# A change to a kernel

A Trainium2 kernel in Tile. Each change is traced through the code before it is run; then its result is given, and at the end why.

## The inputs

From the reference program:

~~~python
D_MODEL = 1024
BATCH = 1
SEQ = 1024
DEPTH = 2
N_MIXERS = 2
CONV_EXPAND = 2
CONV_WIDTH = D_MODEL * CONV_EXPAND
CONV_K = 3
HEAD_DIM = 64
HEADS_PER_GROUP = D_MODEL // HEAD_DIM
DILATED_GROUPS = ((128, 1), (512, 4), (2048, 16))
N_GROUPS = len(DILATED_GROUPS)
ATTN_WIDTH = HEADS_PER_GROUP * HEAD_DIM
QKV_COLS = N_GROUPS * 3 * ATTN_WIDTH
BLOCK = 128
N_BUCKETS = 32
MAX_DISTANCE = 2048
EPS = 1e-6
N_CONV_LAYERS = (DEPTH + 1) // 2
N_ATTN_LAYERS = DEPTH // 2
kernel_name = "hybrid_shortconv_dilated_attn_trunk"
_drawn_inputs = setup_inputs
def setup_inputs(seed: int = 0) -> dict:
    key = jax.random.key(seed)
    ks = jax.random.split(key, 12)
    f32 = jnp.float32
    nc, na = N_CONV_LAYERS, N_ATTN_LAYERS
    x = jax.random.normal(ks[0], (BATCH, SEQ, D_MODEL), f32)
    conv_norm = 1.0 + 0.1 * jax.random.normal(ks[1], (nc, D_MODEL), f32)
    conv_w_in = jax.random.normal(ks[2], (nc, D_MODEL, 4 * CONV_WIDTH), f32) * D_MODEL ** -0.5
    conv_w = jax.random.normal(ks[3], (nc, CONV_K, CONV_WIDTH), f32) * CONV_K ** -0.5
    conv_w_out = jax.random.normal(ks[4], (nc, CONV_WIDTH, D_MODEL), f32) * CONV_WIDTH ** -0.5
    attn_norm = 1.0 + 0.1 * jax.random.normal(ks[5], (na, D_MODEL), f32)
    attn_w_in = jax.random.normal(ks[6], (na, D_MODEL, QKV_COLS + ATTN_WIDTH), f32) * D_MODEL ** -0.5
    attn_q_gain = 1.0 + 0.1 * jax.random.normal(ks[7], (na, N_GROUPS, HEAD_DIM), f32)
    attn_k_gain = 1.0 + 0.1 * jax.random.normal(ks[8], (na, N_GROUPS, HEAD_DIM), f32)
    attn_w_out = jax.random.normal(ks[9], (na, ATTN_WIDTH, D_MODEL), f32) * ATTN_WIDTH ** -0.5
    rel_bias = 0.5 * jax.random.normal(ks[10], (N_BUCKETS, N_GROUPS * HEADS_PER_GROUP), f32)
    return {"x": x, "conv_norm": conv_norm, "conv_w_in": conv_w_in, "conv_w": conv_w,
            "conv_w_out": conv_w_out, "attn_norm": attn_norm, "attn_w_in": attn_w_in,
            "attn_q_gain": attn_q_gain, "attn_k_gain": attn_k_gain, "attn_w_out": attn_w_out,
            "rel_bias": rel_bias}
def setup_inputs(seed=0):
    import zlib
    import numpy as np
    out = dict(_drawn_inputs(seed))
    spreads = {}
    factors = {'attn_norm': 4.017, 'attn_q_gain': 8.0, 'attn_k_gain': 8.0}
    for name, (base, spread) in spreads.items():
        noise = np.random.default_rng([zlib.crc32(name.encode()), seed]).standard_normal(out[name].shape)
        drawn = base * np.exp(spread * noise) if base else spread * noise
        out[name] = __import__('jax').numpy.asarray(drawn.astype(out[name].dtype))
    for name, factor in factors.items():
        out[name] = (out[name] * factor).astype(out[name].dtype)
    return out
~~~

## The kernel

This version passes the check below. Parts that the changes do not touch are left out, as marked.

~~~python
import math
from contextlib import ExitStack
import numpy as np
import concourse.bass as bass
import concourse.tile as tile
from concourse import mybir
from concourse._compat import with_exitstack
F32 = mybir.dt.float32
F32R = mybir.dt.float32r
I32 = mybir.dt.int32
AF = mybir.ActivationFunctionType
OP = mybir.AluOpType
AX = mybir.AxisListType
PSUM = bass.MemoryType.PSUM
DRAM = bass.MemoryType.DRAM
P = 128
D = 1024
S = 1024
KT = D // P
HALF = 512
PAD = 64
E = 2048
NE = E // P
H = 16
HP = H // 2
G = 3
EPS = 1e-6
NEG = -1.0e30
@with_exitstack
def trunk(ctx: ExitStack, tc: tile.TileContext, a, out):
    nc = tc.nc
    consts = ctx.enter_context(tc.tile_pool(name="consts", bufs=1))
    dram = ctx.enter_context(tc.tile_pool(name="dram", bufs=1, space=DRAM))
    even = ctx.enter_context(tc.tile_pool(name="even", bufs=1, side="right"))
    nc.gpsimd.memset(even.tile([P, 8], F32, name="even"), 0.0)
    later = []
    def const(name, shape):
        t = consts.tile(shape, F32, name=name)
        later.append((t, name))
        return t
    def load_consts():
        for t, name in later:
            nc.sync.dma_start(t, a[name])
    def raw_row(src):
        raw = wp.tile([P, 1024], F32, name="wraw", tag="wraw", bufs=2)
        nc.sync.dma_start(raw, src)
        return raw
    def rsqrt(pool, src, n, name, y=None):
        if y is None:
            y = pool.tile([P, n], F32, name=name, tag=name)
        t = pool.tile([P, n], F32, name=name + "t", tag=name + "t")
        nc.vector.tensor_scalar(y.bitcast(I32), src.bitcast(I32), -0.5, 1597463007.0, op0=OP.mult, op1=OP.add)
        for _ in range(3):
            nc.vector.tensor_tensor(t, y, y, op=OP.mult)
            nc.vector.scalar_tensor_tensor(t, t, -0.5, src, op0=OP.mult, op1=OP.mult)
            nc.vector.scalar_tensor_tensor(y, t, 1.5, y, op0=OP.add, op1=OP.mult)
        return y
    g1 = consts.tile([P, KT], F32, name="conv_norm")
    nc.sync.dma_start(g1, a["conv_norm"])
    ident = const("ident", [P, P])
# ... lines 61 to 64 left out
    ng1 = consts.tile([P, KT], F32, name="ng1")
    ng2 = consts.tile([P, KT], F32, name="ng2")
    nc.vector.tensor_scalar(ng1, g1, -1.0, None, op0=OP.mult)
    ones = consts.tile([P, 1], F32, name="ones")
    nc.gpsimd.memset(ones, 1.0)
    ms2 = consts.tile([P, 8], F32, name="ms2")
    rtok = consts.tile([P, 8], F32, name="rtok")
    er2 = consts.tile([P, 32], F32, name="er2")
    sqacc = consts.tile([P, S], F32, name="sqacc")
    def mean_square(pool, acc, ps, n, view):
        for j in range(n):
            nc.tensor.matmul(ps[:, j:j + 1], view(acc, j), ones, start=True, stop=True)
    def stats(hf, pool, tmp):
        h4 = slice(4 * hf, 4 * hf + 4)
        ps = pool.tile([P, HALF], F32, name="st", tag="st")
        mean_square(tmp, sqacc, ps, 4, lambda t, j: t[:, hf * HALF + j * P:hf * HALF + (j + 1) * P])
        nc.vector.tensor_scalar(ms2[:, h4], ps[:, :4], 1.0 / D, EPS, op0=OP.mult, op1=OP.add)
        rsqrt(tmp, ms2[:, h4], 4, "rt", rtok[:, h4])
    def spread(hf, src, pool):
        cs = slice(hf * HALF, hf * HALF + HALF)
        pb = pool.tile([P, HALF], F32, name="st", tag="st")
        for j in range(4):
            b = hf * 4 + j
            nc.tensor.transpose(pb[:, j * P:(j + 1) * P], src[:, b:b + 1].to_broadcast([P, P]), ident)
        if src is rtok:
            nc.scalar.activation(R1[:, cs], pb, AF.Copy)
        else:
            mt = ftile()
            mc = mt.rearrange("p (c q) -> p c q", q=32)
            nc.vector.transpose(mc, pb.rearrange("p (c q) -> p c q", q=32))
            nc.vector.tensor_scalar(er2[:, hf * 16:(hf + 1) * 16], mc[:, :, 0], 8.0 * EPS, None, op0=OP.mult)
    R1 = sqacc
    x1d = dram.tile([KT, P, S], F32, name="x1d")
    vecd = dram.tile([G, H, 512], F32, name="vecd")
    sk0 = dram.tile([H, P * 385], F32, name="sk0")
    sk1 = dram.tile([H, P * 385], F32, name="sk1")
    sk2 = dram.tile([H, P * 257], F32, name="sk2")
    qkd = dram.tile([HP, G, 2, P, S], F32, name="qkd")
    vd = dram.tile([HP, G, 2, P, HALF], F32, name="vd")
    zd = dram.tile([HP, P, S], F32, name="zd")
    nld = dram.tile([HP, S, 2, 4], F32, name="nld")
    fd = dram.tile([HP, G, 2, S], F32, name="fd")
    ydc = dram.tile([2, NE, P, HALF], F32, name="ydc")
    def half(hf):
        return slice(hf * HALF, hf * HALF + HALF)
    def blk(t, g, b):
        if g == 0:
            return t[:, b * P:(b + 1) * P]
        if g == 1:
            return t.rearrange("p (n s c) -> p c n s", n=2, c=4)[:, b // 2, b % 2]
        return t[:, b * P:(b + 1) * P]
    with tc.tile_pool(name="wq", bufs=1) as wq, tc.tile_pool(name="sle", bufs=1) as sle, \
            tc.tile_pool(name="sl", bufs=1) as sl, \
            tc.tile_pool(name="fp", bufs=1, side="right") as fp, \
            tc.tile_pool(name="pp", bufs=3, space=PSUM) as pp, tc.tile_pool(name="cps", bufs=4, space=PSUM) as cps, tc.tile_pool(name="cst", bufs=1, space=PSUM) as cst:
        R2 = sqacc
        B, X = {}, {}
        def block(slot):
            pool = sle if slot in "ef" else sl
            return pool.tile([P, 4, 2, HALF], F32R, name="blk" + slot, tag="blk" + slot)
        def ftile():
            t = fp.tile([P, HALF], F32, name="f", tag="f", bufs=12)
            return t
        def gtile():
            t = cp.tile([P, HALF], F32, name="g", tag="g", bufs=3)
            return t
        def raw_w(src, parts=1):
            t = wq.tile([P, 1024], F32, name="wr", tag="wr", bufs=2)
            for c in range(parts):
                cs = slice(c * 1024 // parts, (c + 1) * 1024 // parts)
                nc.sync.dma_start(t[:, cs], src[:, cs])
            return t
        def split_w(src):
            t = wq.tile([P, 2, HALF], F32R, name="ws", tag="ws", bufs=8)
            nc.scalar.activation(t[:, 0], src, AF.Copy)
            nc.vector.tensor_tensor(t[:, 1], src, t[:, 0].bitcast(F32), op=OP.subtract)
            return t
# ... lines 142 to 159 left out
        def square(hf, kt):
            cs = slice(hf * HALF, hf * HALF + HALF)
            xt = X[hf, kt]
            if kt == 0:
                nc.scalar.activation(sqacc[:, cs], xt, AF.Square)
            else:
                nc.scalar.activation(xt, xt, AF.Square)
                nc.vector.tensor_tensor(sqacc[:, cs], sqacc[:, cs], xt, op=OP.add)
        def mixed(T):
            def x_tile(hf, kt):
                t = ftile()
                nc.sync.dma_start(t, a["x"][hf, kt])
                return t
            def put(n, i, t):
                if i == 0:
                    T[n] = block(" dcef"[n])
                nc.scalar.activation(T[n][:, i, 0], t, AF.Copy)
                nc.vector.tensor_tensor(T[n][:, i, 1], t, T[n][:, i, 0].bitcast(F32), op=OP.subtract)
# ... lines 178 to 194 left out
        def row_stats(hf):
            cs = slice(hf * HALF, hf * HALF + HALF)
            ps = cst.tile([P, HALF], F32, name="st", tag="st")
            mean_square(cp, sqacc, ps, 4, lambda t, j: t[:, hf * HALF + j * P:hf * HALF + (j + 1) * P])
            ms = cp.tile([P, 4], F32, name="ms", tag="ms")
            nc.vector.tensor_scalar(ms, ps[:, :4], 1.0 / D, EPS, op0=OP.mult, op1=OP.add)
            rts[hf] = rsqrt(cp, ms, 4, "rt")
        def row_spread(hf):
            cs = slice(hf * HALF, hf * HALF + HALF)
            rt = rts[hf]
            pb = cst.tile([P, HALF], F32, name="st", tag="st")
            for j in range(4):
                nc.tensor.transpose(pb[:, j * P:(j + 1) * P], rt[:, j:j + 1].to_broadcast([P, P]), ident)
            nc.scalar.activation(R[:, cs], pb, AF.Copy)
            nc.scalar.activation(R2[:, cs], R[:, cs], AF.Square)
        def tables(v):
# ... lines 211 to 215 left out
            def use():
                pv = cst.tile([P, HALF], F32, name="st", tag="st")
                nc.tensor.matmul(pv[:H], rel[:, v * H:(v + 1) * H], oh, start=True, stop=True)
                vs = ftile()[:H]
                nc.scalar.activation(vs, pv[:H], AF.Copy)
                nc.gpsimd.dma_start(vecd[v], vs)
            return use
        def skew(v, h0):
            sk, w = ((sk0, 384), (sk1, 384), (sk2, 256))[v]
            tc.keep_in_program_order(
                nc.gpsimd.dma_start(sk[h0:h0 + 4].rearrange("h (i m) -> i h m", m=w + 1)[:, :, :w],
                                    vecd[v, h0:h0 + 4][None, :, :w].to_broadcast([P, 4, w])))
        def prepare(s1_, s2_):
# ... lines 229 to 231 left out
            def mix(x, y, op):
                t = wq.tile([P, HALF], F32, name="sr", tag="sr", bufs=3)
                nc.gpsimd.tensor_tensor(t, x, y, op=op)
                return t
# ... lines 236 to 252 left out
            yield w
        def product(ps, w, b, new, end):
            for k in range(4):
                ws = slice(k * P, k * P + P)
                nc.tensor.matmul(ps, w[:, 0, ws], b[:, k, 0], start=new and k == 0, stop=False,
                                 skip_group_check=not new)
                nc.tensor.matmul(ps, w[:, 0, ws], b[:, k, 1], start=False, stop=False, skip_group_check=not new)
                nc.tensor.matmul(ps, w[:, 1, ws], b[:, k, 0], start=False, stop=end and k == 3,
                                 skip_group_check=not new)
        def copied(ps):
            t = ftile()
            nc.scalar.activation(t, ps, AF.Copy)
            return t
        def added(ps, m):
            nc.vector.tensor_tensor(m, ps, m, op=OP.add)
            return m
# ... lines 269 to 285 left out
        with tc.tile_pool(name="rp", bufs=1, side="right") as rp, tc.tile_pool(name="cp", bufs=2, side="right") as cp, \
                tc.manual_schedule(engines={mybir.EngineType.PE}):
            R = rp.tile([P, S], F32, name="R")
            rel = cp.tile([33, G * H], F32, name="rel", tag="rel", bufs=1)
            VB, US, TS, SZ = {}, {}, {}, {}
            def vb_of(e):
                if e not in VB:
                    VB[e] = cp.tile([P, 2 + S], F32, name="vb", tag="vb")
                    nc.gpsimd.memset(VB[e][:, 0:2], 0.0)
                return VB[e]
            def gate_z(e, hf, z):
                nc.scalar.activation(z, z, AF.Silu)
                nc.gpsimd.tensor_tensor(z, z, R[:, half(hf)], op=OP.mult)
                SZ[e, hf] = z
            def taps(e, hf):
                t = gtile()
                o, vb = hf * HALF, VB[e]
                nc.scalar.activation(t, vb[:, o:o + HALF], AF.Copy, scale=cw[:, e, 0:1])
                nc.vector.scalar_tensor_tensor(t, vb[:, o + 1:o + 1 + HALF], cw[:, e, 1:2], t, op0=OP.mult, op1=OP.add)
                nc.vector.scalar_tensor_tensor(t, vb[:, o + 2:o + 2 + HALF], cw[:, e, 2:3], t, op0=OP.mult, op1=OP.add)
                TS[e, hf] = t
            def close(e, hf, b):
                t = TS[e, hf]
                nc.vector.tensor_tensor(t, b, t, op=OP.mult)
                nc.gpsimd.tensor_tensor(t, t, SZ[e, hf], op=OP.mult)
                nc.gpsimd.dma_start(ydc[hf, e], t)
            W = {}
            def products(k, hf, pool=cps):
                ps = pool.tile([P, HALF], F32, name="pp", tag="pp")
                for kt in range(KT):
                    w, b = W[k][kt // 4], B[kt // 4, hf]
                    ws = slice(kt % 4 * P, kt % 4 * P + P)
                    nc.tensor.matmul(ps, w[:, 0, ws], b[:, kt % 4, 0], start=(kt == 0), stop=False)
                    nc.tensor.matmul(ps, w[:, 0, ws], b[:, kt % 4, 1], start=False, stop=False)
                    nc.tensor.matmul(ps, w[:, 1, ws], b[:, kt % 4, 0], start=False, stop=(kt == KT - 1))
                return ps
# ... lines 322 to 335 left out
            def plain_w(e, k, parts):
                r = raw_w(a["conv_w_in"][e, k], parts)
                W[k] = [split_w(r[:, :HALF]), split_w(r[:, HALF:])]
# ... lines 339 to 374 left out
            def pair(n, w):
                e, pr = pairs[n]
                v = {}
                def p1():
                    v["x"] = pp.tile([P, HALF], F32, name="pp", tag="pp")
                    product(v["x"], w[1], B[0, 0], True, True)
                    v["m1"] = copied(v["x"])
                def p2():
                    z = cps.tile([P, HALF], F32, name="pp", tag="pp")
                    product(z, w[2], B[1, 0], True, True)
                    c11 = added(z, v["m1"])
                    if pr == 0:
                        nc.gpsimd.tensor_tensor(c11, c11, R2[:, half(0)], op=OP.mult)
                        US[e, 0] = c11
                    else:
                        nc.gpsimd.tensor_tensor(c11, c11, R[:, half(0)], op=OP.mult)
                        gate_z(e, 0, c11)
                def p6():
                    product(v["x"], w[6], T[2], False, True)
                    v["u2"] = copied(v["x"])
                def p5():
                    v["z"] = cps.tile([P, HALF], F32, name="pp", tag="pp")
                    product(v["z"], w[5], T[1], True, True)
                def p7():
                    product(v["x"], w[7], T[3], False, True)
                    v["c22"] = added(v["z"], copied(v["x"]))
                def p4():
                    product(v["x"], w[4], T[4], False, True)
                    if pr == 0:
                        nc.vector.tensor_tensor(vb_of(e)[:, 2:2 + HALF], v["x"], US[e, 0], op=OP.mult)
                        taps(e, 0)
                    else:
                        close(e, 0, v["x"])
                def p3():
                    product(v["z"], w[3], B[1, 1], False, True)
                    c12 = added(v["z"], v["u2"])
                    if pr == 0:
                        nc.gpsimd.tensor_tensor(c12, c12, R2[:, half(1)], op=OP.mult)
                        nc.vector.tensor_tensor(vb_of(e)[:, 2 + HALF:2 + S], v["c22"], c12, op=OP.mult)
                        taps(e, 1)
                    else:
                        nc.gpsimd.tensor_tensor(c12, c12, R[:, half(1)], op=OP.mult)
                        gate_z(e, 1, c12)
                        close(e, 1, v["c22"])
                return {1: p1, 2: p2, 3: p3, 4: p4, 5: p5, 6: p6, 7: p7}
            use = {}
            def between(n, at):
                e, pr = pairs[n]
                if at or pr:
                    return
                if 3 <= e < 6:
                    use.pop(e - 3)()
                if 2 <= e < 5:
                    use[e - 2] = tables(e - 2)
                if e >= 4:
                    skew((e - 4) // 4, 4 * ((e - 4) % 4))
            strassen([[a["conv_w_in"][e, 2 * pr + i] for i in range(2)] for e, pr in pairs], pair, between,
                     lambda: next(mix))
        with tc.tile_pool(name="ev", bufs=1, side="right", reuse_waits="tile") as ev, tc.tile_pool(name="xb", bufs=1, side="right", reuse_waits="tile") as xb, \
                tc.tile_pool(name="sm", bufs=2, side="right", reuse_waits="tile") as sm, \
                tc.manual_schedule(engines={mybir.EngineType.PE}):
            nc.gpsimd.memset(ev.tile([P, PAD], F32, name="even2", tag="even2"), 0.0)
            nc.vector.tensor_scalar(ng2, g2, -1.0, None, op0=OP.mult)
            Y, part = {}, {}
            def parts_of(dst, i, src, scale=None):
                hi, lo = dst[:, i, 0], dst[:, i, 1]
                if scale is None:
                    nc.scalar.activation(hi, src, AF.Copy)
                    nc.vector.tensor_tensor(lo, src, hi.bitcast(F32), op=OP.subtract)
                else:
                    nc.scalar.activation(hi, src, AF.Copy, scale=scale)
                    nc.vector.scalar_tensor_tensor(lo, src, scale, hi.bitcast(F32), op0=OP.mult, op1=OP.subtract)
            def load_y(hf, q):
                Y[hf, q] = block(("abcd", "gabc")[hf][q])
                for i in range(4):
                    y = ftile()
                    nc.sync.dma_start(y, ydc[hf, 4 * q + i])
                    parts_of(Y[hf, q], i, y)
            def out_w(dt, c):
                r = raw_w(a["conv_w_out"][dt, c], 2)
                return [split_w(r[:, :HALF]), split_w(r[:, HALF:])]
            def x1_tile(hf, kt):
                t = ftile()
                nc.sync.dma_start(t, x1d[kt, :, half(hf)])
                return t
            B, T, V1, V3 = {}, {}, {}, {}
            WO, ps = {}, {}
            def chunk(hf, dt, q):
                if q == 0:
                    ps[dt] = pp.tile([P, HALF], F32, name="pp", tag="pp")
                w, b = WO[dt, q // 2][q % 2], Y[hf, q]
                for k in range(4):
                    ws = slice(k * P, k * P + P)
                    nc.tensor.matmul(ps[dt], w[:, 0, ws], b[:, k, 0], start=(q == k == 0), stop=False)
                    nc.tensor.matmul(ps[dt], w[:, 0, ws], b[:, k, 1], start=False, stop=False)
                    nc.tensor.matmul(ps[dt], w[:, 1, ws], b[:, k, 0], start=False, stop=(q == k == 3))
            def row(hf, dt):
# ... lines 472 to 489 left out
                else:
                    if i == 0:
                        T[2] = xb.tile([P, 4, 2, HALF], F32R, name="xb", tag="xb")
# ... lines 493 to 503 left out
            def next_half(q):
                if q == 0:
                    load_y(1, 0)
                    for dt in order[:2]:
                        WO[dt, 0] = out_w(dt, 0)
                else:
                    load_y(1, q)
# ... lines 511 to 546 left out
            def sources(p):
                if p[0] == "qk":
                    return [a["wqk"][p[1], p[2], i] for i in range(2)]
                if p[0] == "v":
                    return [a["wv"][units[p[1] + i]] for i in range(2)]
                return [a["wz"][p[1] + i] for i in range(2)]
            space = {}
            def spare():
                if not space:
                    space["t"] = block("c").rearrange("p a b c -> p (a b c)").bitcast(F32)
                return space["t"]
            def out_tile(which):
                return spare()[:, 2 * S + which * S:3 * S + which * S]
            due = {}
            def pair(n, w):
# ... lines 562 to 564 left out
                def got(col, hf, t, ps=None):
                    cs = half(hf)
                    if kind == "qk":
# ... lines 568 to 570 left out
                        if "st" not in u:
                            u["st"] = sm.tile([P, 2, 32], F32, name="st", tag="st")
                        sq = ftile()
                        nc.scalar.activation(sq, t, AF.Square)
                        nc.vector.tensor_reduce(out=u["st"][:, col, hf * 16:(hf + 1) * 16],
                                                in_=sq.rearrange("p (c q) -> p c q", q=32), op=OP.add, axis=AX.X,
                                                apply_transpose=True)
# ... lines 578 to 593 left out
                def norm():
                    pst = cst.tile([P, HALF], F32, name="st", tag="st")
                    nc.tensor.matmul(pst[:, :64], swap, u["st"].rearrange("p w c -> p (w c)"), start=True, stop=True)
                    ag = sm.tile([P, 2, 32], F32, name="ag", tag="ag", bufs=1)
# ... lines 598 to 621 left out
                def turn(col, q):
                    hp, g = units[p[1] + col]
                    vt = spare()[:, col * S:col * S + S]
                    if q:
                        pv = cps.tile([P, 4, P], F32, name="pp", tag="pp")
                    else:
                        pv = cst.tile([P, 4, P], F32, name="st", tag="st")
# ... lines 629 to 641 left out
                def p1():
                    v["x"] = pp.tile([P, HALF], F32, name="pp", tag="pp")
                    product(v["x"], w[1], B[0, 0], True, True)
                    v["m1"] = copied(v["x"])
                def p2():
                    z = cps.tile([P, HALF], F32, name="pp", tag="pp")
                    product(z, w[2], B[1, 0], True, True)
                    got(0, 0, added(z, v["m1"]))
                def p6():
                    product(v["x"], w[6], T[2], False, True)
                    v["u2"] = copied(v["x"])
                def p5():
                    v["z"] = cps.tile([P, HALF], F32, name="pp", tag="pp")
                    product(v["z"], w[5], T[1], True, True)
                def p7():
                    product(v["x"], w[7], T[3], False, True)
                    got(1, 1, added(v["z"], copied(v["x"])))
                def p4():
                    product(v["x"], w[4], T[4], False, True)
                    got(1, 0, None, v["x"])
                def p3():
                    product(v["z"], w[3], B[1, 1], False, True)
                    got(0, 1, added(v["z"], v["u2"]))
                return {1: p1, 2: p2, 3: p3, 4: p4, 5: p5, 6: p6, 7: p7}
            def between(n, at):
                if 7 * n + at in rest:
                    for f, i in rest[7 * n + at]:
                        f(i)
                if n == 1 and at == 0:
                    stats(1, cst, sm)
                elif n == 1 and at == 4:
                    spread(1, rtok, cst)
                elif n == 1 and at == 6:
                    spread(1, ms2, cst)
                for f in due.pop((n, at), ()):
                    f()
            def third(i):
                if i == 0:
                    T[3] = block("g")
                parts_of(T[3], i, V3[i])
            def fourth(i):
                if i == 0:
                    T[4] = block("a")
                t, kt = x1_tile(0, i + 4), i + 4
                nc.vector.scalar_tensor_tensor(t, t, g2[:, kt:kt + 1], V1[i], op0=OP.mult, op1=OP.subtract)
                parts_of(T[4], i, t)
            def lower(i):
                if i == 0:
                    B[1, 1] = block("b")
                parts_of(B[1, 1], i, x1_tile(1, i + 4), g2[:, i + 4:i + 5])
            rest = {0: [(third, 0), (third, 1)], 1: [(third, 2)], 2: [(third, 3)], 3: [(fourth, 0), (fourth, 1)],
                    4: [(fourth, 2)], 5: [(fourth, 3), (lower, 0)], 6: [(lower, 1), (lower, 2)], 7: [(lower, 3)]}
            strassen([sources(p) for p in pairs], pair, between, lambda: None)
            for n in range(len(pairs), len(pairs) + 2):
                for at in range(7):
                    for f in due.pop((n, at), ()):
                        f()
    wp = ctx.enter_context(tc.tile_pool(name="wp", bufs=4, reuse_waits="tile"))
    with tc.tile_pool(name="sp", bufs=1, space=PSUM) as sp, tc.tile_pool(name="ptp", bufs=2, space=PSUM) as ptp, \
            tc.tile_pool(name="opp", bufs=2, space=PSUM) as opp, tc.tile_pool(name="pp1", bufs=1, space=PSUM) as pp1, \
            tc.tile_pool(name="fbp", bufs=2, reuse_waits="tile") as fbp, \
            tc.tile_pool(name="ap", bufs=2, reuse_waits="tile") as ap, \
            tc.tile_pool(name="sm", bufs=2, reuse_waits="tile") as sm, \
            tc.manual_schedule(engines={getattr(mybir.EngineType, e)
                                        for e in ("PE", "DVE", "Activation", "Pool", "SP")}):
        def parts_tile():
            t = ap.tile([P, 2, S], F32R, name="y2", tag="y2", bufs=7)
            return t
        QK, VS, SZ, y2, part = {}, {}, {}, {}, {}
        acc = [ap.tile([P, S], F32, name="acc", tag=f"acc{dt}", bufs=1) for dt in range(KT)]
        def loads(hp, g):
            QK[hp, g] = [ap.tile([P, S], F32, name="qk", tag="qk", bufs=6) for _ in range(2)]
            for i in range(2):
                nc.sync.dma_start(QK[hp, g][i], qkd[hp, g, i])
            if g == 2:
                SZ[hp] = ap.tile([P, S], F32, name="sz", tag="sz", bufs=2)
                nc.sync.dma_start(SZ[hp], zd[hp])
        def load_v(hp, g):
            VS[hp, g] = ap.tile([P, 8, P], F32, name="V", tag="V", bufs=3)
            for q in range(2):
                nc.sync.dma_start(VS[hp, g][:, 4 * q:4 * q + 4].rearrange("p a b -> p (a b)"), vd[hp, g, q])
        banks = [sp.tile([P, 4, P], F32, name="ps", tag=f"ps{i}") for i in range(3)]
        for t in banks:
            nc.vector.memset(t, 0.0)
        turns = [0]
        def scores():
            turns[0] += 1
            return banks[turns[0] % 3]
        O = {}
        flip = [0]
        def copy(dst, src, s):
            flip[0] += 1
            if s == 0 and flip[0] % 4 == 1:
                nc.vector.tensor_copy(dst, src)
            else:
                nc.scalar.activation(dst, src, AF.Copy)
        def attention(hp, g):
            u = {}
            lo, up = slice(0, 64), slice(64, 128)
            def prefetch():
                bt = []
                sk, w = ((sk0, 384), (sk1, 384), (sk2, 256))[g]
                for s in range(2):
                    b0 = ap.tile([P, 256], F32, name="bt", tag="bt", bufs=6)
                    rows = sk[2 * hp + s, 127:127 + P * w].rearrange("(i m) -> i m", m=w)
                    if g == 2:
                        for hs in (lo, up):
                            nc.sync.dma_start(b0[hs, :64], rows[:64, :64])
                    else:
                        nc.sync.dma_start(b0, rows[:, :256])
                    bt.append(b0)
                u["bt"] = bt
            def begin():
                u["nl"] = sm.tile([P, 8, 4], F32, name="nl", tag="nl", bufs=3)
            def nml(j, s):
                return u["nl"][:, j, s:s + 1], u["nl"][:, j, 2 + s:3 + s]
            def make(js, first):
                c, xs, pts = [], [], []
                def A():
                    if first:
                        begin()
                    q, k = QK[hp, g]
                    ps = [scores() for _ in range(2)]
                    todo = []
                    flat = [t.rearrange("p a b -> p (a b)") for t in ps]
                    for n, j in enumerate(js) if g == 2 else ():
                        for h in range(2):
                            cols = slice((8 * h + j) * 64, (8 * h + j) * 64 + 64)
                            for s, hs in enumerate((lo, up)):
                                nc.tensor.matmul(flat[s][64 * h:64 * h + 64, n * 64:n * 64 + 64], q[hs, cols],
                                                 k[hs, cols], start=True, stop=True)
                        todo.append((slice(n * 64, n * 64 + 64), j, slice(0, 64)))
                        if n % 2 == 0:
                            c.append((n // 2, j, 2 * j, True, True))
                    for n, j in enumerate(js) if g < 2 else ():
                        alone = j == 0 if g == 0 else j < 4
                        x0, nk = 2 * n, 1 if alone else 2
                        b = 2 * (j % 4) + j // 4 if g == 1 else j
                        vb = [b] if alone else [b - 1, b]
                        kv = slice(vb[0] * P, (b + 1) * P)
                        for s, hs in enumerate((lo, up)):
                            out_ = ps[s][:, x0:x0 + nk].rearrange("p a b -> p (a b)")
                            if alone:
                                nc.tensor.matmul(out_, q[hs, b * P:(b + 1) * P], k[hs, kv], start=True, stop=True)
                        if not alone:
                            for h in range(2):
                                for s, hs in enumerate((lo, up)):
                                    nc.tensor.matmul(ps[s][64 * h:64 * h + 64, x0:x0 + 2].rearrange("p a b -> p (a b)")
                                                     [:, 64 * h:64 * h + 192],
                                                     q[hs, b * P + 64 * h:b * P + 64 * h + 64],
                                                     k[hs, kv.start + 64 * h:kv.start + 64 * h + 192],
                                                     start=True, stop=True)
                        todo.append((slice(x0 * P, (x0 + nk) * P), j, slice(0 if nk == 2 else 128, 256)))
                        c.extend((x0 + i, j, vb[i], i == 0, i == nk - 1) for i in range(nk))
                    for s in range(2):
                        xs.append(ap.tile([P, 4, P], F32, name="xs", tag="xs", bufs=6))
                        for cols, j, bs in todo:
                            nm, L = nml(j, s)
                            x = xs[s].rearrange("p a b -> p (a b)")[:, cols]
                            nc.vector.tensor_tensor_reduce(out=x, in0=flat[s][:, cols],
                                                           in1=u["bt"][s][:, bs], op0=OP.add, op1=OP.min, scale=-1.0,
                                                           scalar=3e38, accum_out=nm)
                            nc.scalar.activation(x, x, AF.Exp, bias=nm, scale=-1.0, accum_out=L)
                def B():
                    n = len(c)
                    for s in range(2):
                        pt = ptp.tile([P, 4, P], F32, name="pt", tag="pt")
                        for i in range(n):
                            nc.tensor.transpose(pt[:, i], xs[s][:, c[i][0]], ident)
                        pts.append(ap.tile([P, 4, P], F32, name="pts", tag="pts", bufs=6))
                        copy(pts[s][:, :n], pt[:, :n], s)
                def C():
                    for q in ((0, 1) if g == 2 else (js[0] // 4,)):
                        if js[0] == 0 or (g < 2 and js[0] == 4):
                            u["po", q] = opp.tile([P, HALF], F32, name="po", tag="po")
                    V = VS[hp, g]
                    for i, (x, j, vb, f, l) in enumerate(c):
                        for a in range(2) if g == 2 else ():
                            for s, hs in enumerate((lo, up)):
                                for h in range(2):
                                    rows = slice(64 * h, 64 * h + 64)
                                    nc.tensor.matmul(u["po", h][hs, (vb + a) * 64:(vb + a) * 64 + 64],
                                                     V[rows, vb + a, hs], pts[s][rows, i, 64 * a:64 * a + 64],
                                                     start=True, stop=True)
                        for s, hs in enumerate((lo, up)) if g < 2 else ():
                            po = u["po", j // 4][hs]
                            po = po.rearrange("p (s c) -> p c s", c=4) if g == 1 else \
                                po.rearrange("p (b t) -> p b t", b=4)
                            nc.tensor.matmul(po[:, j % 4], V[:, vb, hs], pts[s][:, i], start=f, stop=l)
                    if js[-1] == 7 or (g < 2 and js[-1] == 3):
                        for q in ((0, 1) if g == 2 else (js[0] // 4,)):
                            finish(q)
                return [A, B, C]
            def finish(q):
                if q == 0:
                    O[hp, g] = ap.tile([P, S], F32, name="o", tag="o", bufs=5)
                if g == 2:
                    nc.vector.tensor_copy(O[hp, g].rearrange("p (i a h r) -> p h r a i", a=2, h=2, r=4)[:, q],
                                          u["po", q].rearrange("p (r a i) -> p r a i", r=4, a=2))
                else:
                    nc.vector.tensor_copy(O[hp, g][:, half(q)], u["po", q])
            def store():
                if g == 2:
                    u["ml"] = sm.tile([P, 8, 2, 4], F32, name="ml", tag="ml", bufs=1)
                    for a, hs in enumerate((lo, up)):
                        nc.gpsimd.dma_start(u["ml"][hs], nld[hp].rearrange("(i a r) g e -> a i r g e", a=2, r=8)[a])
                elif g == 0:
                    nc.gpsimd.dma_start(nld[hp, :, 0].rearrange("(b t) e -> t b e", b=8), u["nl"])
                else:
                    for n in range(2):
                        nc.gpsimd.dma_start(nld[hp, :, 1].rearrange("(n s c) e -> n s c e", n=2, c=4)[n],
                                            u["nl"][:, 4 * n:4 * n + 4])
            def weights():
                ml = u["ml"]
                nm = u["nl"][:, :, 0:2]
                f = sm.tile([P, 8, 3, 2], F32, name="f", tag="f", bufs=1)
                mx = sm.tile([P, 8, 1, 2], F32, name="mx", tag="mx", bufs=1)
                nc.vector.tensor_tensor(mx[:, :, 0], ml[:, :, 0, 0:2], ml[:, :, 1, 0:2], op=OP.min)
                nc.vector.tensor_tensor(mx[:, :, 0], mx[:, :, 0], nm, op=OP.min)
                nc.vector.tensor_tensor(f[:, :, 0:2], mx.to_broadcast([P, 8, 2, 2]), ml[:, :, :, 0:2], op=OP.subtract)
                nc.vector.tensor_tensor(f[:, :, 2], mx[:, :, 0], nm, op=OP.subtract)
                nc.scalar.activation(f, f, AF.Exp)
                u["f"] = f, mx
            def shares():
                ml = u["ml"]
                L = u["nl"][:, :, 2:4]
                f, mx = u["f"]
                den = sm.tile([P, 8, 3, 2], F32, name="den", tag="den", bufs=1)
                fo = u["fo"] = sm.tile([P, 3, 2, 8], F32, name="fo", tag="fo", bufs=1)
                nc.vector.tensor_tensor(den[:, :, 0:2], f[:, :, 0:2], ml[:, :, :, 2:4], op=OP.mult)
                nc.vector.tensor_tensor(den[:, :, 2], f[:, :, 2], L, op=OP.mult)
                nc.vector.tensor_tensor(den[:, :, 0], den[:, :, 0], den[:, :, 1], op=OP.add)
                nc.vector.tensor_tensor(mx[:, :, 0], den[:, :, 0], den[:, :, 2], op=OP.add)
                nc.vector.reciprocal(mx, mx)
                nc.vector.tensor_tensor(fo.rearrange("p w s r -> p r w s"), f, mx.to_broadcast([P, 8, 3, 2]), op=OP.mult)
            def store_shares():
                for a, hs in enumerate((lo, up)):
                    nc.gpsimd.dma_start(fd[hp].rearrange("w s (i a r) -> a i w s r", a=2, r=8)[a], u["fo"][hs])
            def spread(w):
                fb = u["fb", w] = fbp.tile([P, S], F32, name="fb", tag="fb") if w else sqacc
                for s, hs in enumerate((lo, up)):
                    nc.gpsimd.dma_start(fb[hs], fd[hp, w, s][None, :].to_broadcast([64, S]))
            def scale(w):
                nc.vector.tensor_tensor(O[hp, w], O[hp, w], u["fb", w], op=OP.mult)
            def add(w):
                nc.gpsimd.tensor_tensor(O[hp, 1], O[hp, 1], O[hp, w], op=OP.add)
            def gate():
                nc.vector.tensor_tensor(SZ[hp], O[hp, 1], SZ[hp], op=OP.mult)
            def high():
                y2[hp] = parts_tile()
                nc.scalar.activation(y2[hp][:, 0], SZ[hp], AF.Copy)
            def low():
                nc.vector.tensor_tensor(y2[hp][:, 1], SZ[hp], y2[hp][:, 0].bitcast(F32), op=OP.subtract)
            def wide():
                for w in (2, 1, 0):
                    t = u["wide", w] = ap.tile([P, S], F32, name="qk", tag="qk", bufs=6)
                    t = t.rearrange("p (r s d) -> p r s d", r=8, s=2)
                    src = u["fo"][:, w].rearrange("p s r -> p r s")[:, :, :, None].to_broadcast([P, 8, 2, 64])
                    if w == 1:
                        nc.scalar.activation(t, src, AF.Copy)
                    else:
                        nc.vector.tensor_copy(t, src)
            def spread_last(hf):
                for w in (2, 1, 0):
                    fb = u["fb", w] = scores().rearrange("p a b -> p (a b)")
                    mine = ident.rearrange("p (a h i) -> p h a i", a=2, h=2)[:, hf]
                    for r in range(8):
                        nc.tensor.matmul(fb.rearrange("p (i a r) -> p r a i", a=2, r=8)[:, r],
                                         u["wide", w][:, r * P:r * P + P], mine, start=True, stop=True)
            def last(hf, i):
                h, z = half(hf), SZ[hp][:, half(hf)]
                if i == 0:
                    for w in (2, 1, 0):
                        nc.vector.tensor_tensor(O[hp, w][:, h], O[hp, w][:, h], u["fb", w], op=OP.mult)
                elif i == 1:
                    for w in (2, 0):
                        nc.vector.tensor_tensor(O[hp, 1][:, h], O[hp, 1][:, h], O[hp, w][:, h], op=OP.add)
                    nc.vector.tensor_tensor(z, O[hp, 1][:, h], z, op=OP.mult)
                    if hf == 0:
                        y2[hp] = [ap.tile([P, S], F32R, name="qk", tag="qk", bufs=6) for _ in range(2)]
                    nc.scalar.activation(y2[hp][0][:, h], z, AF.Copy)
                else:
                    nc.vector.tensor_tensor(y2[hp][1][:, h], z, y2[hp][0][:, h].bitcast(F32), op=OP.subtract)
            steps = []
            for q in range(2):
                for js in ([[2 * q, 2 * q + 4, 2 * q + 1, 2 * q + 5]] if g == 2 else
                           [[4 * q, 4 * q + 1], [4 * q + 2, 4 * q + 3]]):
                    st = make(js, not steps)
                    steps.append({lag: [f] for lag, f in zip((0, LB, LC), st)})
            end = steps[-1]
            end.setdefault(0 if g == 2 else 1, []).append(store)
            if g == 2:
                if hp == HP - 1:
                    steps[-2][3] = steps[-2].pop(LC)
                    end[3] = end.pop(LC)
                    todo = [(2, shares), (2, wide), (3, lambda: spread_last(0)), (3, lambda: last(0, 0)),
                            (3, lambda: last(0, 1))]
                    ending.update(turn=end.pop(LB)[0], weights=weights, spread=spread_last, last=last)
                else:
                    todo = [(LB, weights), (3, shares), (3, store_shares), (3, lambda: spread(2)),
                            (3, lambda: spread(1)), (3, lambda: spread(0)), (8, lambda: scale(2)),
                            (9, lambda: scale(1)), (9, lambda: add(2)), (10, lambda: scale(0)),
                            (10, lambda: add(0)), (12, gate), (12, high), (13, low)]
                for lag, f in todo:
                    end.setdefault(lag, []).append(f)
            return steps, prefetch
        LB, LC = 2, 4
        LD = 13
        W, ending = {}, {}
        def dense(ps, kts, dt, hf, first, last):
            ws, cs = slice(dt * P, dt * P + P), half(hf)
            for kt in kts:
                whi, wlo = W[kt][:, 0], W[kt][:, 1]
                hi, lo = y2[kt] if kt == HP - 1 else (y2[kt][:, 0], y2[kt][:, 1])
                nc.tensor.matmul(ps, whi[:, ws], hi[:, cs], start=first and kt == kts[0], stop=False)
                nc.tensor.matmul(ps, whi[:, ws], lo[:, cs], start=False, stop=False)
                nc.tensor.matmul(ps, wlo[:, ws], hi[:, cs], start=False, stop=last and kt == kts[-1])
        raws = {}
        def fetch(kt):
            raws[kt] = raw_row(a["wo"][kt])
        def split(kt):
            W[kt] = parts_tile()
            nc.scalar.activation(W[kt][:, 0], raws[kt], AF.Copy)
        def split_low(kt):
            nc.vector.tensor_tensor(W[kt][:, 1], raws[kt], W[kt][:, 0].bitcast(F32), op=OP.subtract)
        def residual(dt, hf):
            nc.sync.dma_start(acc[dt][:, half(hf)], x1d[dt, :, half(hf)])
        def bank(name):
            if name in ("pd", "po"):
                return (pp1 if name == "pd" else opp).tile([P, HALF], F32, name=name, tag=name)
            t = scores() if name == "ps" else ptp.tile([P, 4, P], F32, name=name, tag=name)
            return t.rearrange("p a b -> p (a b)")
        sums = []
        def some(kts, dt, hf, name):
            ps = bank(name)
            dense(ps, kts, dt, hf, True, True)
            sums.append((ps, acc[dt][:, half(hf)]))
        def add_sums():
            while sums:
                ps, x = sums.pop(0)
                nc.vector.tensor_tensor(x, ps, x, op=OP.add)
        steps, at = [], {}
        for un in units:
            st, prefetch = attention(*un)
            at[un] = len(steps), prefetch
            steps += st
        begins, extra = {}, {}
        for un, (k, prefetch) in at.items():
            begins.setdefault(max(-1, k - 6), []).extend([prefetch, lambda un=un: loads(*un)])
        tiles = [(dt, hf) for hf in range(2) for dt in range(KT)]
        def when(k, f, *x):
            begins.setdefault(k, []).append(lambda: f(*x))
        for un, (k, prefetch) in at.items():
            when(max(0, k - 2), load_v, *un)
        for i, (dt, hf) in enumerate(tiles):
            when(6 + 2 * i, residual, dt, hf)
        for r in range(3):
            k0 = at[2 * r + 2, 0][0] + LD
            k = k0
            for i, (dt, hf) in enumerate(tiles):
                late = k >= len(steps)
                name = "pd" if not late else (("pd", "ps"), ("pd", "ps"), ("pd", "pt"), ("pt", "pd"))[
                    min(k - len(steps), 3)][i % 2]
                if i >= 14:
                    name = "po"
                extra.setdefault(k, []).append(lambda r=r, dt=dt, hf=hf, name=name:
                                               some((2 * r, 2 * r + 1), dt, hf, name))
                k += (i % 2 if i < 13 else 0) if late else 1
        for kt in range(KT):
            k = at[kt // 2 * 2 + 2, 0][0] + LD - 4 + kt % 2 if kt < 6 else len(steps) - 5 + kt % 2
            when(k - 4 - kt % 2, fetch, kt)
            when(k, split, kt)
            when(k + 1, split_low, kt)
        when(len(steps), ending["turn"])
        when(len(steps), ending["weights"])
        for f in begins.pop(-1):
            f()
        k = 0
        while k < len(steps) + LC - 1 or any(x >= k for x in extra):
            add_sums()
            for lag in (0, 1, LC, 3, *range(LC + 1, 15), LB):
                for f in steps[k - lag].get(lag, ()) if 0 <= k - lag < len(steps) else ():
                    f()
            for f in extra.get(k, ()):
                f()
            for f in begins.get(k, ()):
                f()
            k += 1
        def close(ps, dt, hf):
            x = acc[dt][:, half(hf)]
            nc.vector.tensor_tensor(x, ps, x, op=OP.add)
            nc.sync.dma_start(out[dt, :, half(hf)], x)
        last = ending["last"]
        add_sums()
        first = [(dt, hf, bank(name)) for (dt, hf), name in zip(tiles, ("pt", "pt", "po", "po", "pd"))]
        for dt, hf, ps in first:
            dense(ps, (6,), dt, hf, True, False)
        ending["spread"](1)
        last(1, 0)
        last(0, 2)
        for dt, hf, ps in first:
            dense(ps, (7,), dt, hf, False, True)
        last(1, 1)
        for dt, hf, ps in first[:2]:
            close(ps, dt, hf)
        last(1, 2)
        for dt, hf, ps in first[2:]:
            close(ps, dt, hf)
        for i, (dt, hf) in enumerate(tiles[5:]):
            ps = bank(("ps", "ps", "ps", "pt", "pt", "po", "po", "pd", "ps", "ps", "ps")[i])
            dense(ps, (6, 7), dt, hf, True, True)
            close(ps, dt, hf)
def t5_bucket(dist):
    d = np.maximum(dist, 1).astype(np.float32)
    large = 16 + (np.log(d / np.float32(16)) / np.float32(math.log(2048 / 16)) * np.float32(16)).astype(np.int32)
    return np.where(dist < 16, dist, np.minimum(large, 31))
def onehots():
    oh = np.zeros((G, 33, 512), np.float32)
    m = np.arange(512)
    n = 127 - m
    for v, (step, dil, ok) in enumerate([
            (255 - m, 1, m < 383),
            (255 - m, 4, m < 383),
            (n, 16, m < 255)]):
        ok = ok & (step >= 0) & (step <= 128)
        row = np.where(ok, t5_bucket(np.clip(step, 0, 128) * dil), 32)
        oh[v, row, m] = 1.0
    return oh
def blocks(w, kt, n):
    k, c = w.shape
    return np.ascontiguousarray(w.reshape(k // (kt * P), kt, P, c // n, n).transpose(3, 0, 2, 1, 4)
                                .reshape(c // n, k // (kt * P), P, kt * n))
def kernel(x, conv_norm, conv_w_in, conv_w, conv_w_out, attn_norm, attn_w_in, attn_q_gain, attn_k_gain, attn_w_out,
# ... lines 1075 to 1086 left out
    arrays = {
# ... lines 1088 to 1097 left out
        "gain": f(np.tile(np.stack([np.asarray(attn_q_gain)[0], np.asarray(attn_k_gain)[0]], 1), (1, 1, 2))
                  .transpose(2, 0, 1)),
        "rel_bias": f(np.asarray(rel_bias)),
        "onehot": onehots(),
        "ident": np.eye(P, dtype=np.float32),
        "swap": sw,
    }
    nc = bacc.Bacc("TRN2", target_bir_lowering=False, num_devices=1)
    args = {n: nc.dram_tensor(f"in_{n}", v.shape, mybir.dt.from_np(v.dtype), kind="ExternalInput").ap()
            for n, v in arrays.items()}
    o = nc.dram_tensor("out_x", (KT, P, S), F32, kind="ExternalOutput").ap()
    with tile.TileContext(nc, schedule_with_timeline_sim=True) as tc:
        trunk(tc, args, o)
    r = run_bass_kernel_spmd(nc, [{f"in_{n}": v for n, v in arrays.items()}], core_ids=[0])
    return f(r.results[0]["out_x"].reshape(D, S).T).reshape(1, S, D)
~~~

## The check

Each version is built for the chip and then run in the instruction-level simulator with its race detector on. The run must end, and the outputs must be finite and agree with the reference within bounds. A version can fail by a data race, a semaphore race, a deadlock, NaN or inf, wrong values, a read of memory that it has not written, or a refusal by the build. The simulator fills memory that was never written with NaN and refuses most reads of bytes that still belong to an earlier tile. Tile gives a tile its slot at its first write; tiles of one tag take their slots in the order in which the code first writes them, while other ready work may be reordered; a deadlock over slots is found when the kernel is built.

## Change 1, to the kernel above

~~~diff
--- before.py
+++ after.py
@@ -756,7 +756,7 @@
             def nml(j, s):
                 return u["nl"][:, j, s:s + 1], u["nl"][:, j, 2 + s:3 + s]
             def make(js, first):
-                c, xs, pts = [], [], []
+                c, xs, pts, exps = [], [], [], []
                 def A():
                     if first:
                         begin()
@@ -798,10 +798,13 @@
                         for cols, j, bs in todo:
                             nm, L = nml(j, s)
                             x = xs[s].rearrange("p a b -> p (a b)")[:, cols]
+                            exps.append((x, nm, L))
                             nc.vector.tensor_tensor_reduce(out=x, in0=flat[s][:, cols],
                                                            in1=u["bt"][s][:, bs], op0=OP.add, op1=OP.min, scale=-1.0,
                                                            scalar=3e38, accum_out=nm)
-                            nc.scalar.activation(x, x, AF.Exp, bias=nm, scale=-1.0, accum_out=L)
+                def E():
+                    for x, nm, L in exps:
+                        nc.scalar.activation(x, x, AF.Exp, bias=nm, scale=-1.0, accum_out=L)
                 def B():
                     n = len(c)
                     for s in range(2):
@@ -831,7 +834,7 @@
                     if js[-1] == 7 or (g < 2 and js[-1] == 3):
                         for q in ((0, 1) if g == 2 else (js[0] // 4,)):
                             finish(q)
-                return [A, B, C]
+                return [A, B, C, E]
             def finish(q):
                 if q == 0:
                     O[hp, g] = ap.tile([P, S], F32, name="o", tag="o", bufs=5)
@@ -901,13 +904,14 @@
                         nc.scalar.activation(t, src, AF.Copy)
                     else:
                         nc.vector.tensor_copy(t, src)
-            def spread_last(hf):
+            def spread_last(hf, a):
+                hs = slice(64 * a + 32 * hf, 64 * a + 32 * hf + 32)
                 for w in (2, 1, 0):
-                    fb = u["fb", w] = scores().rearrange("p a b -> p (a b)")
-                    mine = ident.rearrange("p (a h i) -> p h a i", a=2, h=2)[:, hf]
+                    if a == 0:
+                        u["fb", w] = scores().rearrange("p a b -> p (a b)")
                     for r in range(8):
-                        nc.tensor.matmul(fb.rearrange("p (i a r) -> p r a i", a=2, r=8)[:, r],
-                                         u["wide", w][:, r * P:r * P + P], mine, start=True, stop=True)
+                        nc.tensor.transpose(u["fb", w].rearrange("p (i a r) -> p a r i", a=2, r=8)[:, a, r],
+                                            u["wide", w][hs, r * P:r * P + P], ident[hs, hs])
             def last(hf, i):
                 h, z = half(hf), SZ[hp][:, half(hf)]
                 if i == 0:
@@ -927,15 +931,15 @@
                 for js in ([[2 * q, 2 * q + 4, 2 * q + 1, 2 * q + 5]] if g == 2 else
                            [[4 * q, 4 * q + 1], [4 * q + 2, 4 * q + 3]]):
                     st = make(js, not steps)
-                    steps.append({lag: [f] for lag, f in zip((0, LB, LC), st)})
+                    steps.append({lag: [f] for lag, f in zip((0, LB, LC, "exps"), st)})
             end = steps[-1]
             end.setdefault(0 if g == 2 else 1, []).append(store)
             if g == 2:
                 if hp == HP - 1:
                     steps[-2][3] = steps[-2].pop(LC)
                     end[3] = end.pop(LC)
-                    todo = [(2, shares), (2, wide), (3, lambda: spread_last(0)), (3, lambda: last(0, 0)),
-                            (3, lambda: last(0, 1))]
+                    todo = [(2, shares), (2, wide), (3, lambda: spread_last(0, 0))]
+                    end["pieces"] = [lambda: spread_last(0, 1), lambda: last(0, 0), lambda: last(0, 1)]
                     ending.update(turn=end.pop(LB)[0], weights=weights, spread=spread_last, last=last)
                 else:
                     todo = [(LB, weights), (3, shares), (3, store_shares), (3, lambda: spread(2)),
@@ -1022,7 +1026,11 @@
             for lag in (0, 1, LC, 3, *range(LC + 1, 15), LB):
                 for f in steps[k - lag].get(lag, ()) if 0 <= k - lag < len(steps) else ():
                     f()
+            for f in steps[k].get("exps", ()) if k < len(steps) else ():
+                f()
             for f in extra.get(k, ()):
+                f()
+            for f in steps[k - 3].get("pieces", ()) if 0 <= k - 3 < len(steps) else ():
                 f()
             for f in begins.get(k, ()):
                 f()
@@ -1034,9 +1042,11 @@
         last = ending["last"]
         add_sums()
         first = [(dt, hf, bank(name)) for (dt, hf), name in zip(tiles, ("pt", "pt", "po", "po", "pd"))]
-        for dt, hf, ps in first:
+        for i, (dt, hf, ps) in enumerate(first):
+            if i == 4:
+                ending["spread"](1, 0)
             dense(ps, (6,), dt, hf, True, False)
-        ending["spread"](1)
+        ending["spread"](1, 1)
         last(1, 0)
         last(0, 2)
         for dt, hf, ps in first:
~~~

### Trace

1. Hunks in order.
   - `make`: new list `exps`.
   - A: each (x, nm, L) is stored, and the Exp moves to a new function E. This touches `xs` (6 slots) and `nl` (3 slots) on ScalarE.
   - `make` returns four functions.
   - `spread_last(hf, a)`: 128-row matmuls become 32-row transposes into the `scores()` banks, one call per `a`; it reads `wide` and `ident[hs, hs]`.
   - `steps`: E goes under key "exps".
   - Last unit: `spread_last(0, 0)` stays at lag 3; the rest goes under "pieces".
   - Main loop: "exps" runs after the lag loop, "pieces" after `extra`.
   - Tail: `spread(1, 0)` comes before the fifth `dense`, `spread(1, 1)` after it.

2. Does anything read `x` or `L` before E(k) writes them? A(k) runs at lag 0 of iteration k and E(k) at the end of that iteration's lag loop. B reads `xs` at lag 2. For g < 2, `store` reads `u["nl"]` at lag 1. For g == 2, `store` is at lag 0, just after A, but it only loads `u["ml"]` from `nld`, never this unit's `nl`. `weights` is at lag 2, `shares` at 3. In the last unit (index n-1, n steps), turn and weights are put by `when(len(steps), ...)` at iteration n, and `shares` at n+1. All come after E(n-1). Closed by the lags.

3. Slots of `xs`: two per step, six buffers. A(k) needs the tiles of step k-3, last read by B(k-3) at iteration k-1. Steps k, k-1, k-2 are live, which makes six. First writes are still the `tensor_tensor_reduce` calls in A, so tag order does not move. `nl` has one tile per unit and three slots, and its first write also stays in A.

4. Could moving the Exp close a cycle? All five engines are in `manual_schedule`. ScalarE now has the copies of B(k-2) before E(k). Those copies need PE transposes of B(k-2), which need E(k-2), two iterations back. PE at iteration k needs A(k)'s bank freed by older DVE reads and nothing from E(k). The first B, at k = 2, needs E(0). DVE's reduces precede E and do not wait on it in the same iteration. No cycle.

5. Key lookups: `steps[k - lag].get(lag, ())` uses integers only, so the string keys do not collide. `zip((0, LB, LC, "exps"), st)` pairs A, B, C, E in the order returned. `end.pop(LB)[0]` is still B, and 2 is refilled afterwards by `shares` and `wide`. The while loop runs to at least n+2 (`k < n + 4 - 1`), so "pieces" of step n-1 run at k = n+2. The parameter `a` hides the outer `a` only inside `spread_last`, which does not use it.

6. Is the new arithmetic the same? Before: column i*16 + a*8 + r of row m was wide[64a + 32hf + i, r*128 + m], through `mine`. Now input `wide[hs, r*P:r*P+P]` is [32,128], identity is [32,32] on the diagonal, and the output view `p (i a r) -> p a r i` at [a, r] is [128, 32] with step 16. hf=0, a=1, r=3, i=5 gives column 91 from wide row 69 in both. Two values of a, 8 of r and 32 of i cover all 512 columns before `last` reads them.

7. Operand legality: `hs` starts at 0, 64, 32, 96 for (hf,a) = (0,0), (0,1), (1,0), (1,1); both operands share that start. The Trainium skill's TensorE page allows row positions 0/32/64/96. Input, identity and output are F32, within one bank (512 fp32). No sum accumulates there, so `has_written` clearing loses nothing.

8. Do row tiles collide? `spread_last(0,0)` uses rows 0-31, and (0,1) rows 64-95, into the same three banks. The Trainium skill's PSUM page says different row tiles may not access one bank at the same time and leaves that to software. Within one call all 24 transposes share one row tile. What stands between the calls must be counted.

9. At iteration n+2, `extra` runs between lag 3 and "pieces". `units` is not printed in full; with hp-major order, 10 steps per hp, n = 80 and at[6,0] = 60, so k0 = 73 for r = 2. Tiles 0..6 take k = 73..79; i = 7 takes 80; 8, 9 take 81; 10, 11 take 82; 12..15 take 83. So k = 82 has two `dense` calls, each with 2*3 = 6 matmuls of K = 128. These use every row group, so the first follows the rows-0 transposes and the rows-64 transposes follow the last; the skill's TensorE page has MATMULs start and complete in program order. Twelve full-array matmuls of 512 columns separate the two row tiles.

10. Do those dense calls take a fb bank? Names at k - n = 2 are "pd" and "pt"; `bank` uses `scores()` only for "ps". So the three banks are untouched between the halves. The "ps" sum of k = 81 is read by `add_sums` at the start of 82, before `spread_last(0,0)`.

11. Tail: `first` takes pt, pt, po, po, pd, no "ps". `spread(1,0)` (rows 32-63) overwrites banks read by `last(0, 0)`, a DVE read Tile orders before it. Then `dense(first[4], (6,))` runs 3 full-row matmuls, then `spread(1,1)` (rows 96-127). `last(1,0)` follows both and reads the new `u["fb", w]`. The next "ps" comes after that read.

12. Is there a PE-DVE cycle at n+2? DVE: `add_sums`, finish, then `last(0,0)`, which waits for (0,1), which waits on the dense calls. "pd" was emptied by `add_sums` at the start of 82; "pt" was last read by ScalarE copies. At 83 PE waits on `add_sums`(83), behind `last(0,1)` on DVE, which needs only earlier PE work. `y2` still takes its two `qk` slots after the three `wide` tiles, in the old order.

13. Weighing: E, slots, indices and bank reuse all close. The riskiest access is the second row tile's write into a bank the first has just written. It has no semaphore of its own; what closes it is the dense group printed between the calls, at iteration 82 through `extra` and in the tail through `if i == 4:`. Should the detector demand an explicit wait between row tiles, a PSUM conflict would be the first failure; start partition 96 is a smaller risk. The forecast is a pass.

Verdict before the run: it passes the check (chance of passing: 70 in 100).

### Result

The version failed with a data race.

~~~text
PsumBankConflict: PSUM bank conflict (core 0): PE WRITE(ps_13329) and the earlier PE WRITE(ps_13329) both use PSUM bank 1, partitions 0-31, and nothing orders them: the earlier instruction is PE instruction #9255 and engine PE is only synchronized with PE instructions through #9231. PSUM collision: two Tensor Engine matmuls from different row tiles (stationary operands at SBUF partitions 0 and 64, tiling mode 32x128) write the same PSUM bank quadrant (partitions 0-127 and 0-127) without ordering. The PE array runs different row tiles of one tiling mode concurrently; on trn2 this is NRT error 1004 (PSUM_COLLISION) at 4 or more fp32 columns per matmul and silently wrong sums at 1-2 columns.
Prior Instruction I-17757 :  PE Matmult out=[dt.float32@ps_13329_set+7:[[512, 128], [16, 32]]] in=[dt.float32@ident_67_set:[[128, 32], [1, 32]], dt.float32@qk_17710_set+896:[[1024, 32], [1, 128]]] start_tensor_calc=True stop_tensor_calc=True is_transpose=True tile_size=(32, 128) tile_position=(0, 0) 
Current Instruction I-17789 :  PE Matmult out=[dt.float32@ps_13329_set+8:[[512, 128], [16, 32]]] in=[dt.float32@ident_67_set+8256:[[128, 32], [1, 32]], dt.float32@qk_17710_set+65536:[[1024, 32], [1, 128]]] start_tensor_calc=True stop_tensor_calc=True is_transpose=True tile_size=(32, 128) tile_position=(64, 0) 
~~~

## Trying a fix

The message sets transpose I-17789, tile position (64, 0), against I-17757 at (0, 0): the last rows-0 transpose and the first rows-64 transpose of one `w`, both writing bank 1 of `ps_13329`. PE is synchronized only through #9231, short of the earlier write's #9255. The added `spread_last(hf, a)` calls split a bank between row tiles, and no engine reads it between them. The dense matmuls from `extra`, which step 13 trusted, give queue order and no wait. The tail has the same slip, with rows 32 and 96. A repair can make PE wait for a reader of the first half. Separate banks would need six beside the ones in use; multiplying each `a` half inside `spread_last` supplies that reader at both places.

~~~diff
--- before.py
+++ after.py
@@ -913,10 +913,10 @@
                         nc.tensor.transpose(u["fb", w].rearrange("p (i a r) -> p a r i", a=2, r=8)[:, a, r],
                                             u["wide", w][hs, r * P:r * P + P], ident[hs, hs])
+                    o, f = (t.rearrange("p (i a r) -> p a i r", a=2, r=8)[:, a]
+                            for t in (O[hp, w][:, half(hf)], u["fb", w]))
+                    nc.vector.tensor_tensor(o, o, f, op=OP.mult)
             def last(hf, i):
                 h, z = half(hf), SZ[hp][:, half(hf)]
-                if i == 0:
-                    for w in (2, 1, 0):
-                        nc.vector.tensor_tensor(O[hp, w][:, h], O[hp, w][:, h], u["fb", w], op=OP.mult)
-                elif i == 1:
+                if i == 1:
                     for w in (2, 0):
                         nc.vector.tensor_tensor(O[hp, 1][:, h], O[hp, 1][:, h], O[hp, w][:, h], op=OP.add)
@@ -940,5 +940,5 @@
                     end[3] = end.pop(LC)
                     todo = [(2, shares), (2, wide), (3, lambda: spread_last(0, 0))]
-                    end["pieces"] = [lambda: spread_last(0, 1), lambda: last(0, 0), lambda: last(0, 1)]
+                    end["pieces"] = [lambda: spread_last(0, 1), lambda: last(0, 1)]
                     ending.update(turn=end.pop(LB)[0], weights=weights, spread=spread_last, last=last)
                 else:
@@ -1048,5 +1048,4 @@
             dense(ps, (6,), dt, hf, True, False)
         ending["spread"](1, 1)
-        last(1, 0)
         last(0, 2)
         for dt, hf, ps in first:
~~~

Each first-half multiply waits for its transposes, and the second half's transposes wait for that multiply, because Tile serializes two engines on one bank even at disjoint columns. Per half, 2 x 8 x 32 columns are still scaled once. `finish` precedes the first multiply, and no multiply waits for the dense matmuls, so no cycle appears. The remaining risks are that disjoint-column tracking and a later conflict hidden until now; both look small. Chance of passing: 86 in 100.

The patched version passed the check.

The pass bears out the cause and that `a` = 0 read on VectorE orders the row tiles; the patched version was not run on a chip. This cures the fault. It gives up one multiply per `w` for two, and PE's free run into the second half. "would need six" is false: 256-column halves pair up, so four banks suffice. "no multiply waits for the dense matmuls" is false: PE works in queue order, so the `a` = 1 transposes stand behind the dense calls printed between the halves, and in the tail the `a` = 0 transposes stand behind the four `dense` calls before `i == 4`. Those calls need nothing from these multiplies, so there is still no cycle.

## Why change 1 failed

The rule stands in the message and in the Trainium skill's PSUM page: different row tiles may not access one bank at the same time, and software must prevent it. The old `spread_last` contracted all 128 rows, a single row tile, which protected it. Chip harm is unclear (not run): the page measures unsynchronised row tiles as error 1004 or wrong sums, and no run shows whether full-array matmuls between them prevent overlap.

The trace in hindsight. Step 9 went wrong, and step 11 repeated it for the tail with three matmuls. "Twelve full-array matmuls of 512 columns separate the two row tiles" was taken as ordering. MATMULs that start and complete in program order need not start after the earlier one has completed, and the skill asks software to synchronise row tiles. Step 8 had the right bank and the right question; step 13 even named this access as the riskiest and the conflict as the first failure to expect, then wrongly held that the dense group closes it.

The printed code showed the needed discipline: in A, `enumerate((lo, up))` sends row tiles 0 and 64 to `ps[0]` and `ps[1]`; in C, `rows` go to `u["po", h]`. The patched version keeps the shared bank and puts a VectorE read between the row tiles instead.

To carry over. When a full-height matmul is split into transposes over partition slices, list the row position of every write into each PSUM bank and output quadrant; two different positions of one tiling mode on the same bank and quadrant need a wait or an explicit drain between them, here a wait through a VectorE read, or separate banks, and matmuls in between on PE do not count for this checker.
